# A change to a kernel

A Trainium2 kernel in raw Bass. Each change is traced through the code before it is run; then its result is given, and at the end why.

## The inputs

From the reference program:

~~~python
D_MODEL = 1024
BATCH = 1
SEQ = 512
DEPTH = 1
DEC_BATCH = 8
DEC_SEQ = 8
PAST_LEN = 4096
PAGE_SIZE = 128
HEAD_DIM = 64
N_HEADS_FOX = 8
N_HEADS_DIL = 8
DIL_PATTERNS = ((128, 1), (512, 4), (2048, 16))
N_GROUPS = len(DIL_PATTERNS)
D_FOX = N_HEADS_FOX * HEAD_DIM
D_DIL = N_HEADS_DIL * HEAD_DIM
D_FF = 4 * D_MODEL
ROPE_THETA = 10000.0
EPS = 1e-6
Q_BLOCK = 128
FORGET_BIAS_MIN = 2.0
FORGET_BIAS_MAX = 9.0
D_IN = 3 * D_FOX + N_HEADS_FOX + N_GROUPS * 3 * D_DIL + 2 * D_MODEL
kernel_name = "fox_dilated_gated_hybrid_step"
_drawn_inputs = setup_inputs
def setup_inputs(seed: int = 0) -> dict:
    key = jax.random.key(seed)
    ks = iter(jax.random.split(key, 32))
    nrm = lambda shape, scale=1.0: scale * jax.random.normal(next(ks), shape, jnp.float32)
    n_pages = PAST_LEN // PAGE_SIZE
    n_phys = -(-5 * DEC_BATCH * n_pages // 4)
    head_bias = jnp.linspace(FORGET_BIAS_MIN, FORGET_BIAS_MAX, N_HEADS_FOX, dtype=jnp.float32)
    inp = {}
    inp['x_prompt'] = nrm((BATCH, SEQ, D_MODEL))
    inp['x_sample'] = nrm((DEC_BATCH, DEC_SEQ, D_MODEL))
    inp['cache_fox_k'] = nrm((DEPTH, n_phys, PAGE_SIZE, N_HEADS_FOX, HEAD_DIM))
    inp['cache_fox_v'] = nrm((DEPTH, n_phys, PAGE_SIZE, N_HEADS_FOX, HEAD_DIM))
    inp['cache_fox_logf'] = jax.nn.log_sigmoid(head_bias + nrm((DEPTH, n_phys, PAGE_SIZE, N_HEADS_FOX), 0.5))
    for g, (w, _r) in enumerate(DIL_PATTERNS):
        inp['cache_win%d_kv' % (g + 1)] = nrm((DEPTH, DEC_BATCH, min(w, PAST_LEN), 2, N_HEADS_DIL, HEAD_DIM))
    inp['page_table'] = jax.random.permutation(next(ks), n_phys)[: DEC_BATCH * n_pages].reshape(
        DEC_BATCH, n_pages).astype(jnp.int32)
    inp['norm1_g'] = 1.0 + nrm((DEPTH, D_MODEL), 0.05)
    inp['w_in'] = nrm((DEPTH, D_MODEL, D_IN), D_MODEL ** -0.5)
    inp['b_forget'] = head_bias + nrm((DEPTH, N_HEADS_FOX), 0.1)
    inp['qn_fox_g'] = 1.0 + nrm((DEPTH, HEAD_DIM), 0.05)
    inp['kn_fox_g'] = 1.0 + nrm((DEPTH, HEAD_DIM), 0.05)
    inp['qn_dil_g'] = 1.0 + nrm((DEPTH, N_GROUPS, HEAD_DIM), 0.05)
    inp['kn_dil_g'] = 1.0 + nrm((DEPTH, N_GROUPS, HEAD_DIM), 0.05)
    inp['w_branch_a'] = nrm((DEPTH, D_FOX, D_MODEL), D_FOX ** -0.5)
    inp['w_branch_b'] = nrm((DEPTH, D_DIL, D_MODEL), D_DIL ** -0.5)
    inp['w_out'] = nrm((DEPTH, D_MODEL, D_MODEL), D_MODEL ** -0.5)
    inp['norm2_g'] = 1.0 + nrm((DEPTH, D_MODEL), 0.05)
    inp['w_up'] = nrm((DEPTH, D_MODEL, D_FF), D_MODEL ** -0.5)
    inp['w_down'] = nrm((DEPTH, D_FF, D_MODEL), D_FF ** -0.5)
    return inp
def setup_inputs(seed=0):
    import zlib
    import numpy as np
    out = dict(_drawn_inputs(seed))
    spreads = {}
    factors = {'qn_fox_g': 8.0, 'qn_dil_g': 8.0}
    for name, (base, spread) in spreads.items():
        noise = np.random.default_rng([zlib.crc32(name.encode()), seed]).standard_normal(out[name].shape)
        drawn = base * np.exp(spread * noise) if base else spread * noise
        out[name] = __import__('jax').numpy.asarray(drawn.astype(out[name].dtype))
    for name, factor in factors.items():
        out[name] = (out[name] * factor).astype(out[name].dtype)
    return out
~~~

## The kernel

This version passes the check below. Parts that the changes do not touch are left out, as marked.

~~~python
from contextlib import ExitStack
import numpy as np
import concourse.bass as bass
from concourse import mybir
F32 = mybir.dt.float32
F32R = mybir.dt.float32r
I32 = mybir.dt.int32
ALU = mybir.AluOpType
ACT = mybir.ActivationFunctionType
AX = mybir.AxisListType
P = 128
D_MODEL = 1024
SEQ = 512
DEC_BATCH = 8
DEC_SEQ = 8
# ... lines 16 to 18 left out
HEADS = 8
HEAD_DIM = 64
D_HEADS = HEADS * HEAD_DIM
PAIRS = HEADS // 2
DIL = ((128, 1), (512, 4), (2048, 16))
SETS = 1 + len(DIL)
# ... lines 25 to 35 left out
Q_TILES = SEQ // P
HT = HEADS * DEC_SEQ
# ... lines 38 to 42 left out
def tile_rows(t):
    return P if t < Q_TILES else N_SAMPLE
def products(t):
    return 3 if t < Q_TILES else 2
def project_tokens(nc, a, sem, ident):
    with ExitStack() as ctx:
# ... lines 49 to 134 left out
        def row_target(g, t, part):
            if t == Q_TILES:
# ... lines 137 to 148 left out
        def _(sp):
# ... lines 150 to 156 left out
            sp.dma_start(x_in[:, 0:Q_TILES, :], a["x_prompt"][0].rearrange("(t p) d -> p t d", p=P)).then_inc(x_loaded, 16)
            sp.dma_start(x_in[0:N_SAMPLE, Q_TILES, :], a["x_sample"].rearrange("b t d -> (b t) d")).then_inc(sample_loaded, 16)
# ... lines 159 to 173 left out
            sp.dma_start(a["fox_logf_prompt"][0, 0].rearrange("(t p) h -> p t h", p=P), logf[:, 0:Q_TILES, :]).then_inc(lf_stored, 16)
            sp.dma_start(a["fox_logf_sample"][0].rearrange("b t h -> (b t) h"), logf[0:N_SAMPLE, Q_TILES, :]).then_inc(lf_stored, 16)
# ... lines 176 to 186 left out
            for s in range(SETS):
                g = s - 1
                for c in range(3):
# ... lines 190 to 196 left out
                    for t in range(TILES + ROT_LATE):
                        if c and t < TILES:
                            sp.wait_ge(yt_done, 10 * s + 5 * (c - 1) + t + 3)
                            dst = (a["qt_s"], a["kt_s"])[c - 1][s, :, :, t * P:t * P + P].rearrange("q p n -> p q n")
                            sp.dma_start(dst, y_t[:, t, :].rearrange("p (q n) -> p q n", q=PAIRS)).then_inc(yt_stored, 16)
# ... lines 202 to 226 left out
        def _(gp):
            per = DEC_BATCH // LF_GROUPS
            for i in range(LF_GROUPS):
                gp.dma_start(page_col[:, i:i + 1], a["page_table"][i * per:(i + 1) * per].rearrange("b n -> (b n)").unsqueeze(1)).then_inc(idx_in, 16)
# ... lines 231 to 238 left out
            gp.memset(x_in[N_SAMPLE:, Q_TILES, :], 0.0).then_inc(pad_zeroed, 1)
            gp.wait_ge(pad_zeroed, 2)
            with gp.Fori(0, SETS) as s:
                gp.wait_ge(tables_done, 6 * s + 6)
                gp.wait_ge(rot_free, s + 1)
                for c in range(2):
                    for t in range(TILES):
# ... lines 246 to 248 left out
                        gp.tensor_tensor(heads[1], heads[0], rope_cg[:, c, t, :].unsqueeze(1).to_broadcast([P, HEADS, HEAD_DIM]),
                                         ALU.mult).then_inc(cos_done, 1)
# ... lines 251 to 253 left out
                        gp.tensor_tensor(y_rot[:, t, :], y_cos[:, slot, :], y_sin[:, slot, :], ALU.add).then_inc(rot_done, 1)
        @block.scalar
        def _(act):
            def split_hi(rounds, slot):
                act.wait_ge(slab_loaded[slot], 16 * rounds)
                act.activation(w_hi[:, slot, :], w_raw[:, slot, :], ACT.Copy).then_inc(slab_hi_done, 1)
            act.wait_ge(x_loaded, 16)
            for t in range(TILES):
                if t == Q_TILES:
# ... lines 263 to 269 left out
            act.activation(x_std[:], x_ss[:], ACT.Sqrt, scale=1.0 / D_MODEL, bias=eps_col[:]).then_inc(x_std_done, 1)
            for i in range(LF_GROUPS):
                act.wait_ge(lf_turned, i + 1)
                act.activation(lf_t[:, i], acc[:, 2 * i:2 * i + 2, :].rearrange("p a (h n) -> p (a h) n", n=P), ACT.Copy).then_inc(lf_kept, 1)
            act.wait_ge(wf_loaded, 16)
            act.activation(wf_hi[:], wf_raw[:], ACT.Copy).then_inc(wf_hi_done, 1)
            split_hi(1, 0)
            for u in range(2 * TILES):
# ... lines 278 to 280 left out
                act.activation(xn_hi[:, 4 * half:4 * half + 4, t * P:t * P + r],
                               tp[:, u % 2, :].rearrange("p (k n) -> p k n", k=4)[:, :, 0:r], ACT.Copy).then_inc(x_hi_done, 1)
            split_hi(1, 1)
            act.wait_ge(z_summed, 1)
            for h in range(2):
                act.activation(z_t[:, h * HALF_TOK:(h + 1) * HALF_TOK], acc[0:HEADS, h, 0:HALF_TOK], ACT.Copy).then_inc(z_copied, 1)
# ... lines 287 to 290 left out
            def turned_rows(s, c, t):
# ... lines 292 to 295 left out
                act.activation(y_t[:, t, :], tp[:, slot, :], ACT.Copy).then_inc(yt_done, 1)
            with act.Fori(0, SETS) as s:
                for c in range(3):
                    act.wait_ge(half_used, 3 * s + c + 1)
                    split_hi(3 * s + c + 2, 0)
                    for t in range(TILES):
# ... lines 302 to 304 left out
                        if c == 2:
# ... lines 306 to 308 left out
                            act.activation(v_raw[0:r, t, :], acc[0:r, t, :], ACT.Copy).then_inc(v_half if t == Q_TILES else v_copied, 1)
# ... lines 310 to 315 left out
                        act.activation(y_raw[0:r, slot, :], acc[0:r, t, :], ACT.Copy).then_inc(y_half if t == Q_TILES else raw_done, 1)
                        if t == Q_TILES:
# ... lines 318 to 323 left out
                        act.activation(y_std[:, slot, :], y_ss[:, slot, :], ACT.Sqrt, scale=1.0 / HEAD_DIM, bias=eps_col[:]).then_inc(std_done, 1)
# ... lines 325 to 335 left out
        def _(ve):
# ... lines 337 to 341 left out
            for i in range(LF_GROUPS):
                ve.wait_ge(lf_gathered, 16 * (i + 1))
                ve.tensor_reduce(page_sum[:, i, :], lf_rows[:, i], AX.X, ALU.add).then_inc(page_summed, 1)
# ... lines 345 to 348 left out
            for t in range(TILES):
                ve.scalar_tensor_tensor(out=x_in[:, t, :], in0=x_in[:, t, :], scalar=x_rstd[:, t:t + 1], in1=g1_row[:],
                                        op0=ALU.mult, op1=ALU.mult).then_inc(x_scaled, 1)
# ... lines 352 to 354 left out
            for u in range(2 * TILES):
# ... lines 356 to 359 left out
                if t == Q_TILES:
# ... lines 361 to 368 left out
            def keep_suffix(i):
                ve.wait_ge(sfx_summed, i + 1)
                ve.tensor_tensor(sfx[:, i], acc[:, 2 - 2 * i:4 - 2 * i, :].rearrange("p a (h n) -> p (a h) n", n=P),
                                 page_later[:, i, :].unsqueeze(2).to_broadcast([P, HEADS, P]), ALU.add).then_inc(sfx_kept, 1)
            keep_suffix(0)
            ve.wait_ge(z_turned, 1)
            ve.tensor_tensor(lz[:], tp[:, 0, 0:TILES * HEADS].rearrange("p (t h) -> p t h", t=TILES),
                             bf_row[:].unsqueeze(1).to_broadcast([P, TILES, HEADS]), ALU.add).then_inc(lz_step, 1)
            keep_suffix(1)
            ve.wait_ge(lz_step, 1)
            ve.scalar_tensor_tensor(out=lz_neg[:], in0=lz[:], scalar=-1.0, in1=lz[:], op0=ALU.mult, op1=ALU.min).then_inc(lz_step, 1)
            ve.wait_ge(lz_exp, 1)
            ve.tensor_scalar(lz_u[:], lz_e[:], 1.0, None, ALU.add).then_inc(lz_step, 1)
            ve.wait_ge(lz_step, 3)
            ve.scalar_tensor_tensor(out=lz_d[:], in0=lz_u[:], scalar=-1.0, in1=lz_e[:], op0=ALU.add, op1=ALU.subtract).then_inc(lz_step, 1)
            ve.reciprocal(lz_r[:], lz_u[:]).then_inc(lz_step, 1)
            ve.wait_ge(lz_step, 5)
            ve.tensor_tensor(lz_d[:], lz_d[:], lz_r[:], ALU.mult).then_inc(lz_step, 1)
# ... lines 387 to 391 left out
            ve.tensor_tensor(logf[:], lz[:], lz_d[:], ALU.add).then_inc(lz_step, 1)
            with ve.Fori(0, SETS) as s:
                for c in range(2):
                    scale = (float(HEAD_DIM) ** -0.5, 1.0)[c]
# ... lines 396 to 398 left out
                    for out, table, lo, glo, w in ((rope_cg, cos, 0, 0, HEAD_DIM), (rope_sg, sin, 0, H, H), (rope_sg, sin, H, 0, H)):
                        ve.scalar_tensor_tensor(out=out[:, c, :, lo:lo + w], in0=table[:, :, lo:lo + w], scalar=scale,
                                                in1=gr[:, :, glo:glo + w].to_broadcast([P, TILES, w]),
                                                op0=ALU.mult, op1=ALU.mult).then_inc(tables_done, 1)
                ve.wait_ge(tables_done, 6 * s + 6)
                for c in range(3):
                    split_lo(6 * s + 2 * c + 2, 0)
                    if c == 2:
                        ve.wait_ge(v_half, s + 1)
                        ve.tensor_tensor(v_raw[0:N_SAMPLE, Q_TILES, :], acc[N_SAMPLE:, Q_TILES, :], v_raw[0:N_SAMPLE, Q_TILES, :],
                                         ALU.add).then_inc(v_copied, 1)
                    for t in range(TILES):
# ... lines 411 to 413 left out
                        raw, sq, unit, sn = (z[:, slot, :].rearrange("p (h d) -> p h d", h=HEADS) for z in (y_raw, y_sq, y_unit, y_sin))
                        if t == Q_TILES:
                            ve.wait_ge(y_half, 2 * s + c + 1)
                            ve.tensor_tensor(y_raw[0:N_SAMPLE, slot, :], acc[N_SAMPLE:, t, :], y_raw[0:N_SAMPLE, slot, :], ALU.add).then_inc(y_whole, 1)
                        ve.wait_ge(sq_done, at + 1)
                        ve.tensor_reduce(y_ss[:, slot, :], sq, AX.X, ALU.add).then_inc(ss_done, 1)
# ... lines 420 to 422 left out
                        ve.tensor_tensor(unit, raw, y_rstd[:, slot, :].unsqueeze(2).to_broadcast([P, HEADS, HEAD_DIM]),
                                         ALU.mult).then_inc(unit_done, 1)
# ... lines 425 to 427 left out
                        for lo, other in ((0, H), (H, 0)):
                            last = ve.tensor_tensor(sn[:, :, lo:lo + H], unit[:, :, other:other + H],
                                                    rope_sg[:, c, t, lo:lo + H].unsqueeze(1).to_broadcast([P, HEADS, H]), ALU.mult)
# ... lines 431 to 435 left out
        def _(pe):
# ... lines 437 to 498 left out
            def turn(s, c, t):
# ... lines 500 to 502 left out
                for q in range(PAIRS):
# ... lines 504 to 522 left out
FOX, WIN = 0, 1
GROUP = 2 * P
N_GROUPS = (N_PAGES // 2, 8)
# ... lines 526 to 530 left out
FOX_COLS = PAST_LEN + DEC_SEQ
# ... lines 532 to 537 left out
def group_kind(i):
    return FOX if i < N_GROUPS[FOX] else WIN
def group_set(i):
    return 0 if i < N_GROUPS[FOX] else 1 + WIN_GROUPS[i - N_GROUPS[FOX]][0]
def group_tiles(i):
    return 2 if i < N_GROUPS[FOX] else WIN_GROUPS[i - N_GROUPS[FOX]][2]
def group_first(i):
    return i in (0, N_GROUPS[FOX])
def group_last(i):
    return i in (N_GROUPS[FOX] - 1, LAST)
# ... lines 548 to 551 left out
def group_col(i):
    return sum(group_width(n) for n in range(N_GROUPS[FOX] * group_kind(i), i))
def group_index(b, i):
    return b * PER_BATCH + i
def stream(eng, runs, length, *stages):
    def step(b, n):
        for behind, stage in stages:
            back, i = divmod(n - behind, length)
            at = b + back
            if isinstance(at, int) and not 0 <= at < runs:
                continue
            stage(at, i)
    for n in range(length):
        step(0, n)
    with eng.Fori(0, runs - 1) as before:
        for n in range(length):
            step(before + 1, n)
    for n in range(max(behind for behind, _ in stages)):
        step(runs, n)
def attend_sample(nc, a, sem, ident):
    with ExitStack() as ctx:
# ... lines 573 to 583 left out
        bias = sb("bias2", [HT, FOX_COLS])
        mask = sb("mask", [HT, WIN_COLS])
        qn_hi, qn_lo, kn_hi, kn_lo = (sb(n, [P, SETS, PAIRS, N_SAMPLE], F32R) for n in ("qn_hi", "qn_lo", "kn_hi", "kn_lo"))
# ... lines 587 to 589 left out
        kt_hi = sb("kt_hi", [P, KT_RING, PAIRS, GROUP + DEC_SEQ], F32R)
        kt_lo = sb("kt_lo", [P, KT_RING, PAIRS, GROUP + DEC_SEQ], F32R)
# ... lines 592 to 603 left out
        r_den = sb("r_den", [HT, 2])
# ... lines 605 to 608 left out
        o_t = sb("o_t", [P, 2, PAIRS, N_SAMPLE])
        early = v_raw[:].rearrange("p a i n -> p (a i n)")
        qn_raw, kn_raw = (early[:, at:at + SETS * PAIRS * N_SAMPLE].rearrange("p (s q n) -> p s q n", s=SETS, q=PAIRS)
                          for at in (0, SETS * PAIRS * N_SAMPLE))
        vs_raw = early[0:N_SAMPLE, 2 * SETS * PAIRS * N_SAMPLE:].rearrange("p (s n) -> p s n", s=SETS)
        vs_hi, vs_lo = (x[:].rearrange("p a i n -> p (a i) n")[0:N_SAMPLE, 0:SETS, :] for x in (vv_hi, vv_lo))
        ktp = ps("ktp", [P, 2, PAIRS, GROUP])
# ... lines 616 to 620 left out
        pages_in, in_small, queries_in, sample_v_in = sem("p2_pages_in"), sem("p2_small_in"), sem("p2_queries_in"), sem("p2_sample_v_in")
        bias_in = [sem(f"p2_bias_in{n}") for n in range(N_GROUPS[FOX] // 2)]
        bias_tail, new_summed, new_biased = sem("bias_tail"), sem("new_summed"), sem("new_biased")
        zeroed, wide_laid = sem("q_zeroed"), sem("lfn_laid")
# ... lines 625 to 633 left out
        den_done, r_den_done, o_low_done, o_sum_done, o_done, o_turned, o_out = (
            sem(n) for n in ("den_done", "r_den_done", "o_low_done", "o_sum_done", "o_done", "o_turned", "o_diag"))
# ... lines 636 to 641 left out
        def pieces(i):
            return 2 if group_kind(i) == FOX else 1
# ... lines 644 to 648 left out
        def _(sp):
            sp.dma_start(pages[:], a["page_table"].rearrange("b n -> (b n)").unsqueeze(0)).then_inc(pages_in, 16)
# ... lines 651 to 662 left out
            def load(what, cache, raw, slots, b, i):
                if group_kind(i) == FOX:
# ... lines 665 to 668 left out
                w, at, tiles = WIN_GROUPS[i - N_GROUPS[FOX]]
                rows = a["windows"][w][0, bass.ds(b, 1)].rearrange("a (m r) k h d -> m (a r) k (h d)", r=DIL[w][1])
                sp.dma_start(raw[:, i % RAW_RING, 0:tiles, :], rows[:, at:at + tiles, 0 if what == "K" else 1, :]).then_inc(slots[i % RAW_RING], 16)
            def load_keys(b, i):
# ... lines 673 to 675 left out
                if group_kind(i) == FOX and i % 2 == 0:
# ... lines 677 to 679 left out
                    src = a["sfx_s"][bass.ds(b, 1), :, cols].rearrange("a h n -> (a h) n").unsqueeze(1).to_broadcast([HEADS, DEC_SEQ, 2 * GROUP])
                    sp.dma_start(bias[:, cols], src).then_inc(bias_in[i // 2], 16)
                if isinstance(b, int) and b == 0 and i == 2:
                    for dst, src in ((lfn_raw[:], a["lf_s"][SEQ:N_TOK]), (new_tri[:], a["c_new_tri"]), (mask_new[:], a["c_mask_new"]), (mask[:], a["c_mask_win"])):
                        sp.dma_start(dst, src).then_inc(in_small, 16)
# ... lines 685 to 693 left out
            stream(sp, DEC_BATCH, PER_BATCH, (0, load_keys), (EXP_BEHIND, load_values))
            sp.wait_ge(o_out, 2 * DEC_BATCH + 1)
            for kind in (FOX, WIN):
# ... lines 697 to 699 left out
        def _(gp):
            gp.memset(q_st[:].bitcast(F32), 0.0).then_inc(zeroed, 1)
            gp.sem_inc(v_lo, PER_BATCH)
            def lay_queries(kind, b):
                sets = slice(0, 1) if kind == FOX else slice(1, SETS)
# ... lines 705 to 712 left out
            def per_batch(b, i):
# ... lines 714 to 718 left out
                if i == 0:
                    done(gp, k_scored, group_index(b, N_GROUPS[FOX] - 1) - PER_BATCH)
                    lay_queries(FOX, b)
                    done(gp, s_done, group_index(b, N_GROUPS[FOX] - 1) - PER_BATCH)
                    gp.tensor_copy(bias[:, PAST_LEN:], bias_new[:, bass.ds(b, 1), :].rearrange("p a n -> p (a n)")).then_inc(bias_tail, 1)
# ... lines 724 to 726 left out
            def values_lo(b, i):
# ... lines 728 to 739 left out
            gp.wait_ge(zeroed, 1)
            gp.wait_ge(parts_lo, 2)
            lay_queries(FOX, 0)
            lay_queries(WIN, 0)
            gp.wait_ge(in_small, 64)
            gp.tensor_copy(lfn_wide[:].rearrange("p (h t) -> p h t", t=DEC_SEQ),
                           lfn_raw[:].unsqueeze(2).to_broadcast([N_SAMPLE, HEADS, DEC_SEQ])).then_inc(wide_laid, 1)
            gp.wait_ge(new_biased, 1)
            gp.tensor_copy(bias[:, PAST_LEN:], bias_new[:, 0, :]).then_inc(bias_tail, 1)
            stream(gp, DEC_BATCH, PER_BATCH, (0, per_batch), (EXP_BEHIND, values_lo))
        @block.scalar
        def _(act):
# ... lines 752 to 754 left out
            for dst, src in ((qn_hi, qn_raw), (kn_hi, kn_raw)):
                act.activation(dst[:], src, ACT.Copy).then_inc(parts_hi, 1)
            def out_low(b, i):
# ... lines 758 to 762 left out
                act.activation(o_low[:], o_ps[HT:2 * HT, :], ACT.Copy).then_inc(o_low_done, 1)
            def exponentials(b, i):
# ... lines 765 to 768 left out
                act.activation(prob[:, i % PT_RING, 0:wide], scores[kind][:, at:at + wide], ACT.Exp,
                               bias=neg_mx[:, kind:kind + 1], accum_out=den_parts[:, i:i + 1]).then_inc(p_done, 1)
            def keys_hi(b, i):
                if isinstance(b, int) and b == 0 and i == 6:
                    act.wait_ge(sample_v_in, 16)
                    act.activation(vs_hi, vs_raw, ACT.Copy).then_inc(vs_hi_done, 1)
# ... lines 775 to 777 left out
                if group_new(i):
                    act.activation(kt_hi[:, slot, :, n:n + DEC_SEQ],
                                   kn_hi[:, group_set(i), :, bass.ds(b * DEC_SEQ, DEC_SEQ)].bitcast(F32), ACT.Copy)
                act.activation(kt_hi[:, slot, :, 0:n], ktp[:, i % 2, :, 0:n], ACT.Copy).then_inc(k_hi, 1)
            def values_hi(b, i):
# ... lines 783 to 787 left out
                act.activation(vv_hi[:, slot, 0:tiles, :], v_raw[:, i % RAW_RING, 0:tiles, :], ACT.Copy).then_inc(v_hi, 1)
            stream(act, DEC_BATCH, PER_BATCH, (OUT_BEHIND, out_low), (EXP_BEHIND, exponentials), (0, keys_hi), (EXP_BEHIND, values_hi))
        @block.vector
        def _(ve):
# ... lines 792 to 797 left out
            def keys_lo(b, i):
# ... lines 799 to 804 left out
                if isinstance(b, int) and b == 0 and i == 1:
                    ve.wait_ge(new_summed, 1)
                    ve.tensor_tensor(bias_new[:], s_ps[0:HT, 1, 0:N_SAMPLE].rearrange("p (b n) -> p b n", n=DEC_SEQ),
                                     mask_new[:].unsqueeze(1).to_broadcast([HT, DEC_BATCH, DEC_SEQ]), ALU.add).then_inc(new_biased, 1)
            def scores_low(b, i):
                wide, at = group_width(i), group_col(i)
                kind = group_kind(i)
                if group_kind(i) == FOX and i % 2 == 0:
                    ve.wait_ge(bias_in[i // 2], 16 * (b + 1))
                if i == N_GROUPS[FOX] - 1:
                    ve.wait_ge(bias_tail, b + 1)
                added = (bias if kind == FOX else mask)[:, at:at + wide]
                done(ve, k_scored, group_index(b, i))
                ve.tensor_tensor(s_tmp[:, i % 2, 0:wide], s_ps[HT:2 * HT, i % S_RING, 0:wide], added, ALU.add).then_inc(s_low, 1)
# ... lines 819 to 825 left out
            def scores_sum(b, i):
# ... lines 827 to 830 left out
                ve.tensor_tensor_reduce(out=scores[kind][:, at:at + wide], in0=s_ps[0:HT, i % S_RING, 0:wide], in1=s_tmp[:, i % 2, 0:wide],
                                        scale=1.0, scalar=-3.0e38, op0=ALU.add, op1=ALU.max, accum_out=mx_parts[:, i:i + 1]).then_inc(s_done, 1)
# ... lines 833 to 840 left out
            def maximum(b, i):
# ... lines 842 to 844 left out
                parts = mx_parts[:, N_GROUPS[FOX] * kind:i + 1]
# ... lines 846 to 848 left out
                ve.tensor_scalar(neg_mx[:, kind:kind + 1], mx[:, kind:kind + 1], -1.0, None, ALU.mult).then_inc(mx_neg[kind], 1)
            def denominator(b, i):
# ... lines 851 to 854 left out
                ve.tensor_reduce(den[:, kind:kind + 1], den_parts[:, N_GROUPS[FOX] * kind:i + 1], AX.X, ALU.add).then_inc(den_done, 1)
                ve.wait_ge(den_done, 2 * b + kind + 1)
                ve.reciprocal(r_den[:, kind:kind + 1], den[:, kind:kind + 1]).then_inc(r_den_done, 1)
            def out_rows(b, i):
# ... lines 859 to 863 left out
                ve.tensor_tensor(o_rows[:], o_ps[0:HT, :], o_low[:], ALU.add).then_inc(o_sum_done, 1)
                ve.wait_ge(o_sum_done, job + 1)
                ve.wait_ge(r_den_done, job + 1)
                ve.tensor_scalar(o_rows[:], o_rows[:], r_den[:, kind:kind + 1], None, ALU.mult).then_inc(o_done, 1)
            def out_diagonal(b, i):
# ... lines 869 to 872 left out
                view = pt_ps[:, O_AT:O_AT + PAIRS * 80].rearrange("p (q n) -> p q n", n=80)
# ... lines 874 to 877 left out
            stream(ve, DEC_BATCH, PER_BATCH, (1, keys_lo), (OUT_BEHIND, out_rows), (OUT_TURN_BEHIND, out_diagonal), (3, scores_low), (TURN_P_BEHIND, probs_hi), (3, scores_sum),
                   (TURN_P_BEHIND, probs_lo), (3, maximum), (TURN_P_BEHIND, denominator))
        @block.tensor
        def _(pe):
            for s in (k_turned, k_scored, p_turned, v_summed):
                pe.sem_inc(s, PER_BATCH)
            def turn_probs(b, i):
# ... lines 885 to 887 left out
                if i == OUT_TURN_BEHIND - TURN_P_BEHIND - 1 or i == N_GROUPS[FOX] + OUT_TURN_BEHIND - TURN_P_BEHIND - 1:
# ... lines 889 to 896 left out
            def turn_out(b, i):
# ... lines 898 to 904 left out
                for q in range(PAIRS):
                    last = pe.transpose(pt_ps[:, O_AT + q * HT:O_AT + (q + 1) * HT], o_rows[:, q * P:(q + 1) * P], ident[0:HT, 0:HT])
                last.then_inc(o_turned, 1)
            def turn_keys(b, i):
                arrived(pe, k_in, b, i)
                done(pe, k_lo, group_index(b, i) - 2)
                for n in range(group_tiles(i)):
                    for q in range(PAIRS):
# ... lines 913 to 917 left out
            def score(b, i):
# ... lines 919 to 925 left out
                lots = [(q_st[:, group_set(i), q * P:(q + 1) * P], x[:, i % KT_RING, q, 0:wide]) for q in range(PAIRS) for x in (kt_hi, kt_lo)]
# ... lines 927 to 929 left out
            def sum_values(b, i):
                slot = i % VV_RING
                if i == N_GROUPS[FOX] - 1:
# ... lines 933 to 943 left out
            stream(pe, DEC_BATCH, PER_BATCH, (OUT_TURN_BEHIND, turn_out), (0, turn_keys), (2, score), (TURN_P_BEHIND, turn_probs), (SUM_V_BEHIND, sum_values))
def key_tiles(s, qt):
    return list(range(max(0, qt - 1), qt + 1)) if s == 1 else list(range(qt + 1))
SET_ORDER = (0, 2, 1, 3)
CHUNKS = 2 * Q_TILES * SETS
SCORE_BEHIND, KEEP_BEHIND, EXP_P_BEHIND, RECIP_BEHIND, NORM_BEHIND = 4, 5, 6, 7, 8
TURN_BEHIND, LOW_BEHIND, WEIGH_BEHIND, COPY_BEHIND = 16, 17, 18, 19
# ... lines 951 to 953 left out
def bank_before(i):
    return next(back for back in range(1, CHUNKS) if (i - back) % CHUNKS % BANKS == i % BANKS)
def chunk_kind(i):
    return FOX if i % 4 == 0 else WIN
def unit_ends(i):
    return i % 4 in (0, 3)
def attend_prompt(nc, a, sem, ident):
    with ExitStack() as ctx:
# ... lines 962 to 966 left out
        for qt in range(Q_TILES):
            for s in SET_ORDER:
                s_at[qt, s] = s_cols
                s_cols += len(key_tiles(s, qt)) * P
        pt_step = [P if s == 1 else 3 * P for s in range(SETS)]
        pt_at, pt_cols = [], 0
        for s in range(SETS):
            pt_at.append(pt_cols)
            pt_cols += (Q_TILES - 1) * pt_step[s] + SEQ
        lf = sb("lf", [P, Q_TILES, HEADS])
        cum = sb("cum", [P, 2 * P])
        neg_c = sb("neg_c", [HEADS, SEQ])
        causal = sb("causal", [P, P])
# ... lines 980 to 982 left out
        v_raw = sb("v_raw3", [P, SETS, Q_TILES, P])
        bias = sb("bias", [P, 2, SEQ])
        bias_diag = sb("bias_diag", [P, 2, SEQ])
# ... lines 986 to 989 left out
        v_hi = sb("v_hi3", [P, SETS, Q_TILES, P], F32R)
        v_lo = sb("v_lo3", [P, SETS, Q_TILES, P], F32R)
# ... lines 992 to 994 left out
        neg_mx, den, r_den = (sb(n, [P, 2, Q_TILES]) for n in ("neg_mx3", "den3", "r_den3"))
# ... lines 996 to 1001 left out
        in_small, c_summed, c_copied, c_stored, zeroed = (sem(n) for n in ("in_small3", "c_summed", "c_copied", "c_stored", "q_zeroed3"))
        q_in, k_in, v_in = sem("p3_q_in"), sem("p3_k_in"), sem("p3_v_in")
        bias_in = [sem(f"bias_in3{hh}") for hh in range(2)]
        q_split_hi, q_split, k_split_hi, k_split, v_split_hi, v_split, bias_done = (
            sem(n) for n in ("q_split_hi3", "q_split3", "k_split_hi3", "k_split3", "v_split_hi3", "v_split3", "bias_done3"))
        scored, kept, mx_done, neg_done, exp_done, r_den_done, fox_normed, win_normed = (
# ... lines 1008 to 1011 left out
        N_SMALL = 16 * 4
        UNITS = CHUNKS // 2
# ... lines 1014 to 1016 left out
        def done(eng, s, index):
            eng.wait_ge(s, index + 1 + CHUNKS)
        def at_chunk(p, i):
            return CHUNKS * p + i
        def unit(p, i):
            return UNITS * p + i // 2
        def tiles_of(i):
            _, qt, s = chunk(i)
            return key_tiles(s, qt)
        def unit_probs(i):
            qt = i // 4 % 4
            if chunk_kind(i) == FOX:
                return probs[:, s_at[qt, 0]:s_at[qt, SET_ORDER[1]]]
            return probs[:, s_at[qt, SET_ORDER[1]]:s_at[qt + 1, 0] if qt + 1 < Q_TILES else s_cols]
        def turned_part(x, i):
            _, qt, s = chunk(i)
            tiles, step = tiles_of(i), pt_step[s]
            first = pt_at[s] + tiles[0] * step + qt * P
            if len(tiles) == 1:
                return x[:, first:first + P].unsqueeze(1)
            if step == P:
                return x[:, first:first + len(tiles) * P].rearrange("p (k n) -> p k n", n=P)
            whole = x[:, pt_at[s]:pt_at[s] + Q_TILES * step].rearrange("p (k n) -> p k n", n=step)
            if qt < 3:
                return whole[:, tiles[0]:tiles[-1] + 1, qt * P:(qt + 1) * P]
            shifted = x[:, pt_at[s] + P:pt_at[s] + P + Q_TILES * step].rearrange("p (k n) -> p k n", n=step)
# ... lines 1043 to 1045 left out
        def _(sp):
# ... lines 1047 to 1053 left out
            def load_bias(p, hh):
                src = a["lc_s"][bass.ds(2 * p + hh, 1)].rearrange("h n -> (h n)").partition_broadcast(P)
                sp.dma_start(bias[:, hh, :], src).then_inc(bias_in[hh], 16)
            def copy_windows(p):
                for g in (0, 1):
                    for i in range(2):
                        keep = DIL[g][0] - DEC_SEQ
                        dst = a["win_sample"][g][0, bass.ds(2 * p + i, 1), 0:keep].rearrange("b r k h d -> (b r) (k h d)")
                        src = a["windows"][g][0, bass.ds(2 * p + i, 1), DEC_SEQ:].rearrange("b r k h d -> (b r) (k h d)")
                        sp.dma_start(dst, src).then_inc(window_copied, 16)
            def store(p):
                sp.wait_ge(o_copied, 4 * p + 4)
                hold(sp)
                for kind in (FOX, WIN):
                    sp.dma_start(a["o_s"][kind, bass.ds(p, 1), :, 0:SEQ].rearrange("q p n -> p (q n)"), o_sb[:, kind, :]).then_inc(o_stored, 16)
                sp.wait_ge(o_stored, 32 * p + 32)
                hold(sp)
            sp.dma_start(lf[:], a["lf_s"][0:SEQ].rearrange("(t p) h -> p t h", p=P)).then_inc(in_small, 16)
            sp.dma_start(cum[:], a["c_cum"]).then_inc(in_small, 16)
            load_queries(0)
            load_keys(0)
            sp.dma_start(causal[:], a["c_causal"]).then_inc(in_small, 16)
            sp.dma_start(masks[:], a["c_masks"]).then_inc(in_small, 16)
            sp.wait_ge(c_copied, 1)
            sp.dma_start(a["lc_s"], neg_c[:]).then_inc(c_stored, 16)
            load_values(0)
            sp.wait_ge(c_stored, 16)
            for hh in range(2):
                load_bias(0, hh)
            with sp.Fori(0, PAIRS - 1) as p:
                sp.wait_ge(k_split, SETS * p + SETS)
                hold(sp)
                load_keys(p + 1)
                sp.wait_ge(q_split, 2 * p + 2)
                hold(sp)
                load_queries(p + 1)
                done(sp, kept, at_chunk(p, 12))
                hold(sp)
                load_bias(p + 1, 0)
                sp.wait_ge(v_split, p + 1)
                hold(sp)
                load_values(p + 1)
                done(sp, kept, at_chunk(p, 28))
                hold(sp)
                load_bias(p + 1, 1)
                copy_windows(p)
                store(p)
            copy_windows(PAIRS - 1)
            store(PAIRS - 1)
            sp.wait_ge(window_copied, 16 * 4 * PAIRS)
        @block.gpsimd
        def _(gp):
            for hh in range(2):
                other = slice(64 - 64 * hh, 128 - 64 * hh)
                for x in (q_hi, q_lo):
                    gp.memset(x[other, hh].bitcast(F32), 0.0).then_inc(zeroed, 1)
            def values_lo(p, i):
                if i == 18:
                    gp.wait_ge(v_split_hi, p + 1)
                    gp.tensor_tensor(v_lo[:], v_raw[:], v_hi[:].bitcast(F32), ALU.subtract).then_inc(v_split, 1)
            def normalise(p, i):
                if i % 4 != 3:
                    return
# ... lines 1117 to 1123 stand in the diff
            act.activation(neg_c[:], o_ps[0:HEADS, 0, :], ACT.Copy).then_inc(c_copied, 1)
            act.wait_ge(zeroed, 4)
            def split_inputs(p, i):
                if i in (0, 8):
                    hh = i // 8
                    rows = slice(64 * hh, 64 * hh + 64)
                    act.wait_ge(q_in, 16 * (p + 1))
                    done(act, scored, at_chunk(p, 16 * hh + 15) - CHUNKS)
                    act.activation(q_hi[rows, hh], q_raw[rows], ACT.Copy).then_inc(q_split_hi, 1)
                if 1 <= i <= SETS:
                    s = SET_ORDER[i - 1]
                    act.wait_ge(k_in, 16 * (p + 1))
                    done(act, scored, at_chunk(p, 28 + i - 1) - CHUNKS)
                    act.activation(k_hi[:, s], k_raw[:, s], ACT.Copy).then_inc(k_split_hi, 1)
                if i == 18:
                    act.wait_ge(v_in, 16 * SETS * (p + 1))
                    act.wait_ge(weighed, JOBS * p)
                    act.activation(v_hi[:], v_raw[:], ACT.Copy).then_inc(v_split_hi, 1)
            def exponentials(p, i):
                if not unit_ends(i):
                    return
# ... lines 1145 to 1150 stand in the diff
                if qt == 0:
                    act.wait_ge(weighed, JOBS * p + SETS * hh + i % 4 + 1 - SETS if not isinstance(p, int) else max(0, JOBS * p + SETS * hh + i % 4 + 1 - SETS))
                done(act, turned, at_chunk(p, i))
                act.activation(turned_part(pt_hi, i), t_ps[:, i % BANKS, 0:n].rearrange("p (k n) -> p k n", n=P), ACT.Copy).then_inc(turned_hi, 1)
            def outputs(p, i):
                hh, qt, s = chunk(i)
                if qt < Q_TILES - 1 or not unit_ends(i):
                    return
                kind, rows = chunk_kind(i), slice(64 * hh, 64 * hh + 64)
                if hh == 0 and kind == FOX:
# ... lines 1161 to 1167 stand in the diff
            ve.sem_inc(turned_lo, CHUNKS)
            ve.wait_ge(in_small, N_SMALL)
            def split_inputs(p, i):
                if i in (0, 8):
                    hh = i // 8
                    rows = slice(64 * hh, 64 * hh + 64)
                    ve.wait_ge(q_split_hi, 2 * p + hh + 1)
                    ve.tensor_tensor(q_lo[rows, hh], q_raw[rows], q_hi[rows, hh].bitcast(F32), ALU.subtract).then_inc(q_split, 1)
                if 1 <= i <= SETS:
                    s = SET_ORDER[i - 1]
                    ve.wait_ge(k_split_hi, SETS * p + i)
                    ve.tensor_tensor(k_lo[:, s], k_raw[:, s], k_hi[:, s].bitcast(F32), ALU.subtract).then_inc(k_split, 1)
            def keep(p, i):
                hh, qt, s = chunk(i)
# ... lines 1182 to 1190 stand in the diff
                    lots.append((qt * P, bias_diag[:, hh, qt * P:n]))
                else:
                    end = (2 * P, 2 * P + SEQ, 2 * P + 2 * SEQ)[s - 1]
                    lots = [(0, masks[:, end - n:end])]
                part = 0 if kind == FOX else i % 4 - 1
                done(ve, scored, at_chunk(p, i))
                done(ve, turned, at_chunk(p, i) - CHUNKS // 2)
                hold(ve)
                for k, (lo, added) in enumerate(lots):
                    wide = added.shape[1]
                    last = ve.tensor_tensor_reduce(out=probs[:, at + lo:at + lo + wide], in0=s_ps[:, i % BANKS, lo:lo + wide], in1=added,
                                                   scale=1.0, scalar=-3.0e38, op0=ALU.add, op1=ALU.max,
                                                   accum_out=mx_parts[:, kind, part + k:part + k + 1])
                last.then_inc(kept, 1)
            def maximum(p, i):
                if not unit_ends(i):
                    return
                kind, qt = chunk_kind(i), i // 4 % 4
                parts = 3 if kind == WIN else 2 if qt else 1
                done(ve, kept, at_chunk(p, i))
                ve.tensor_reduce(mx[:, kind:kind + 1], mx_parts[:, kind, 0:parts], AX.X, ALU.max).then_inc(mx_done, 1)
                ve.wait_ge(mx_done, unit(p, i) + 1)
                ve.tensor_scalar(neg_mx[:, kind, qt:qt + 1], mx[:, kind:kind + 1], -1.0, None, ALU.mult).then_inc(neg_done, 1)
            def denominators(p, i):
                if not unit_ends(i):
                    return
# ... lines 1217 to 1234 stand in the diff
            pe.sem_inc(scored, CHUNKS)
            pe.sem_inc(turned, CHUNKS)
            pe.wait_ge(in_small, N_SMALL)
            for m in range(Q_TILES):
                for j in range(m + 1):
                    x = cum[:, 0:P] if j == m else cum[:, P:2 * P]
                    last = pe.matmul(o_ps[0:HEADS, 0, m * P:(m + 1) * P], lf[:, j, :], x, start=(j == 0), stop=(j == m))
            last.then_inc(c_summed, 1)
            def score(p, i):
                hh, qt, s = chunk(i)
                tiles = tiles_of(i)
                if i % 16 == 0:
                    pe.wait_ge(q_split, 2 * p + hh + 1)
                if i < SETS:
                    pe.wait_ge(k_split, SETS * p + i + 1)
                done(pe, kept, at_chunk(p, i) - bank_before(i))
                cols = slice(tiles[0] * P, (tiles[-1] + 1) * P)
                for n, (q, k) in enumerate(((q_hi, k_hi), (q_lo, k_hi), (q_hi, k_lo))):
                    last = pe.matmul(s_ps[:, i % BANKS, 0:len(tiles) * P], q[:, hh, s, qt * P:(qt + 1) * P], k[:, s, cols], start=(n == 0), stop=(n == 2))
                last.then_inc(scored, 1)
            def turn(p, i):
                _, qt, s = chunk(i)
                if i % 4 == 0:
                    pe.wait_ge(fox_normed, UNITS // 2 * p + i // 4 + 1)
                if i % 4 == 1:
                    pe.wait_ge(win_normed, UNITS // 2 * p + i // 4 + 1)
                done(pe, turned_lo, at_chunk(p, i) - bank_before(i))
                hold(pe)
                for n in range(len(tiles_of(i))):
                    last = pe.transpose(t_ps[:, i % BANKS, n * P:(n + 1) * P], probs[:, s_at[qt, s] + n * P:s_at[qt, s] + (n + 1) * P], ident[:])
                last.then_inc(turned, 1)
            def weigh(p, i):
                hh, qt, s = chunk(i)
                kind = chunk_kind(i)
                if qt < Q_TILES - 1:
                    return
                if i == 12:
                    pe.wait_ge(v_split, p + 1)
                if i % 4 < 2:
                    pe.wait_ge(o_copied, 4 * p + 2 * hh + kind - 1 if not isinstance(p, int) else max(0, 4 * p + 2 * hh + kind - 1))
                done(pe, turned_lo, at_chunk(p, i))
                lots = []
                for kt in range(Q_TILES):
                    end = min(kt + 2, Q_TILES) if s == 1 else Q_TILES
                    at = pt_at[s] + kt * pt_step[s]
                    for v, x in ((v_hi, pt_hi), (v_lo, pt_hi), (v_hi, pt_lo)):
                        lots.append((slice(kt * P, end * P), v[:, s, kt, :], x[:, at + kt * P:at + end * P]))
                for n, (cols, v, x) in enumerate(lots):
                    last = pe.matmul(o_ps[:, kind, cols], v, x, start=(i % 4 < 2 and n == 0), stop=(unit_ends(i) and n == len(lots) - 1))
                last.then_inc(weighed, 1)
            stream(pe, PAIRS, CHUNKS, (SCORE_BEHIND, score), (TURN_BEHIND, turn), (WEIGH_BEHIND, weigh))
def finish(nc, a, sem, ident):
    with ExitStack() as ctx:
# ... lines 1288 to 1323 left out
        def _(sp):
# ... lines 1325 to 1335 left out
            for kind in (FOX, WIN):
                sp.dma_start(o_raw[:, kind * PAIRS:(kind + 1) * PAIRS, :], a["o_s"][kind].rearrange("q p n -> p q n")).then_inc(o_in, 16)
                if kind == FOX:
# ... lines 1339 to 1345 left out
            sp.dma_start(h[:, 0:Q_TILES, :], a["x_prompt"][0].rearrange("(t p) d -> p t d", p=P)).then_inc(x_in, 16)
            sp.dma_start(h[0:N_SAMPLE, Q_TILES, :], a["x_sample"].rearrange("b t d -> (b t) d")).then_inc(sample_in, 16)
# ... lines 1348 to 1370 left out
            for c in range(2):
                cols = slice(c * 512, c * 512 + 512)
                y = a["y_prompt"][0].rearrange("(t p) d -> p t d", p=P)
                for t in range(TILES):
                    sp.wait_ge(h_added, 10 * FF_GROUPS + 5 * c + t + 1)
                    dst = y[:, t, cols] if t < Q_TILES else a["y_sample"].rearrange("b t d -> (b t) d")[:, cols]
# ... lines 1377 to 1380 left out
        def _(gp):
            gp.memset(h[N_SAMPLE:, Q_TILES, :], 0.0).then_inc(pad_zeroed, 1)
# ... lines 1383 to 1388 left out
        def _(act):
            def slab_part(n, rounds, slot):
                act.wait_ge(slab_loaded[slot], 16 * rounds)
                act.activation(w_hi[:, slot, :], w_raw[:, slot, :], ACT.Copy).then_inc(slab_hi_done, 1)
            slab_part(0, 1, 0)
            for kind in (FOX, WIN):
                part = slice(kind * PAIRS, (kind + 1) * PAIRS)
                act.wait_ge(o_in, 32)
                act.activation(left_hi[:, part, 0:N_TOK], o_raw[:, part, :], ACT.Copy).then_inc(o_hi_done, 1)
                if kind == FOX:
                    slab_part(1, 1, 1)
            for f in range(KT):
                act.wait_ge(gated, f + 1)
                act.activation(right_hi[:, f, 0:N_TOK], first[:, f % 2, :], ACT.Copy).then_inc(mix_hi, 1)
# ... lines 1403 to 1410 left out
            def turned_hi(t):
                r = tile_rows(t)
                for u in (2 * t, 2 * t + 1):
                    act.wait_ge(hn_turned, u + 1)
                    act.activation(left_hi[:, 4 * (u % 2):4 * (u % 2) + 4, t * P:t * P + r],
                                   acc[:, 2 + u % 2, :].rearrange("p (k n) -> p k n", k=4)[:, :, 0:r], ACT.Copy).then_inc(hn_hi, 1)
            act.wait_ge(eps_set, 1)
            for t in range(TILES):
# ... lines 1419 to 1423 left out
                act.activation(std[:, t:t + 1], ss[:, t:t + 1], ACT.Sqrt, scale=1.0 / D_MODEL, bias=eps_col[:]).then_inc(std_done, 1)
# ... lines 1425 to 1427 left out
            with act.Fori(0, FF_GROUPS) as g:
# ... lines 1429 to 1432 left out
                for f in range(KT):
# ... lines 1434 to 1439 left out
                    act.activation(right_hi[:, f, 0:N_TOK], second[:, f % 2, :], ACT.Copy).then_inc(u_hi, 1)
# ... lines 1441 to 1445 left out
        def _(ve):
# ... lines 1447 to 1450 left out
            for kind in (FOX, WIN):
                part = slice(kind * PAIRS, (kind + 1) * PAIRS)
                ve.wait_ge(o_hi_done, kind + 1)
                ve.tensor_tensor(left_lo[:, part, 0:N_TOK], o_raw[:, part, :], left_hi[:, part, 0:N_TOK].bitcast(F32), ALU.subtract).then_inc(o_lo_done, 1)
            for f in range(KT):
# ... lines 1456 to 1459 left out
                for kind, out in ((FOX, first), (WIN, second)):
                    b = 4 * (f % 2) + 2 * kind
                    last = ve.tensor_tensor(by_half(out[:, f % 2, :]), acc[:, b:b + 2, 0:HALF_TOK], by_half(gates[:, f % 2, kind, :]), ALU.mult)
                last.then_inc(both_gated, 1)
                ve.wait_ge(both_gated, f + 1)
                ve.tensor_tensor(first[:, f % 2, :], first[:, f % 2, :], second[:, f % 2, :], ALU.add).then_inc(gated, 1)
                ve.wait_ge(mix_hi, f + 1)
                mixed_lo(f, first).then_inc(mix_lo, 1)
            def add(t, c, count, halves):
# ... lines 1469 to 1471 left out
                if t < Q_TILES:
                    ve.tensor_tensor(h[:, t, cols], h[:, t, cols], acc[:, bank, :], ALU.add).then_inc(h_added, 1)
                    return
                ve.tensor_tensor(h[0:r, t, cols], h[0:r, t, cols], acc[0:r, bank, :], ALU.add).then_inc(h_half, 1)
                ve.wait_ge(h_half, halves + c + 1)
                ve.tensor_tensor(h[0:r, t, cols], acc[r:, bank, :], h[0:r, t, cols], ALU.add).then_inc(h_added, 1)
# ... lines 1478 to 1487 left out
            for t in range(TILES):
                add(t, 0, 0, 0)
            ve.wait_ge(g2_in, 16)
            for t in range(TILES):
                add(t, 1, 0, 0)
# ... lines 1493 to 1498 left out
                ve.scalar_tensor_tensor(out=hn[:, t % 2, :], in0=h[:, t, :], scalar=rstd[:, t:t + 1], in1=g2_row[:],
                                        op0=ALU.mult, op1=ALU.mult).then_inc(hn_done, 1)
# ... lines 1501 to 1504 left out
            with ve.Fori(0, FF_GROUPS) as g:
                for f in range(KT):
                    ve.wait_ge(relu_done, 8 * g + f + 3)
                    ve.wait_ge(u_lo, 8 * g + f + 1)
                    ve.tensor_tensor(second[:, f % 2, :], first[:, f % 2, :], first[:, f % 2, :], ALU.mult).then_inc(u_squared, 1)
# ... lines 1510 to 1512 left out
                for c in range(2):
                    for t in range(TILES):
                        add(t, c, 10 * g + 10, 2 * g + 2)
        @block.tensor
        def _(pe):
            pe.sem_inc(relu_done, 2)
            for f in range(KT):
                for kind in (FOX, WIN):
# ... lines 1521 to 1527 left out
                    for k in range(4):
                        for i, (w, x) in enumerate(((w_parts[0], left_hi), (w_parts[1], left_hi), (w_parts[0], left_lo))):
                            for half in range(HALVES):
                                last = pe.matmul(acc[:, 4 * (f % 2) + 2 * kind + half, 0:HALF_TOK], w[:, k, :],
                                                 x[:, kind * PAIRS + k, half * HALF_TOK:(half + 1) * HALF_TOK],
# ... lines 1533 to 1596 left out
def rope_tables():
# ... lines 1598 to 1600 left out
    pos[:Q_TILES] = np.arange(SEQ).reshape(Q_TILES, P)
    pos[Q_TILES, :N_SAMPLE] = PAST_LEN + np.arange(N_SAMPLE) % DEC_SEQ
# ... lines 1603 to 1609 left out
def constants():
# ... lines 1611 to 1616 left out
    fill = lambda keep: np.where(keep, 0.0, NEG)
    new = np.arange(DEC_SEQ)
    win = []
    for at, (g, r, n) in enumerate(WIN_GROUPS):
# ... lines 1621 to 1624 left out
        if group_new(N_GROUPS[FOX] + at):
# ... lines 1626 to 1629 left out
    causal = fill(d >= 0)
    masks = [fill(d <= 0), causal]
# ... lines 1632 to 1634 left out
    out = dict(c_cum=cum, c_causal=causal, c_masks=np.concatenate(masks, 1), c_ident=np.eye(P), c_cos=cos, c_sin=sin, c_tri=tri, c_later=later,
# ... lines 1636 to 1649 left out
SCRATCH = dict(qt_s=(SETS, PAIRS, P, TOK_PAD), kt_s=(SETS, PAIRS, P, TOK_PAD), v_s=(SETS, N_TOK, D_HEADS),
               gate_s=(GATE_TILES, P, N_TOK), lf_s=(TOK_PAD, HEADS), o_s=(2, PAIRS, P, N_TOK), lc_s=(HEADS, SEQ),
# ... lines 1652 to 1677 left out
~~~

## The check

Each version is built for the chip and then run in the instruction-level simulator with its race detector on. The run must end, and the outputs must be finite and agree with the reference within bounds. A version can fail by a data race, a semaphore race, a deadlock, NaN or inf, wrong values, a read of memory that it has not written, or a refusal by the build. The simulator fills memory that was never written with NaN and refuses most reads of bytes that still belong to an earlier tile.

## Change 1, to the kernel above

~~~diff
--- before.py
+++ after.py
@@ -1117,7 +1117,15 @@
                 x, qt = unit_probs(i), i // 4 % 4
                 gp.wait_ge(r_den_done, unit(p, i) + 1)
                 gp.tensor_tensor(x, x, r_den[:, WIN, qt:qt + 1].to_broadcast([P, x.shape[1]]), ALU.mult).then_inc(win_normed, 1)
-            stream(gp, PAIRS, CHUNKS, (RECIP_BEHIND, normalise), (0, values_lo))
+            def diagonals(p, i):
+                if i % 16 == 0:
+                    hh = i // 16
+                    gp.wait_ge(bias_in[hh], 16 * (p + 1))
+                    gp.tensor_tensor(bias_diag[:, hh].rearrange("p (t n) -> p t n", n=P), bias[:, hh].rearrange("p (t n) -> p t n", n=P),
+                                     causal[:].unsqueeze(1).to_broadcast([P, Q_TILES, P]), ALU.add).then_inc(bias_done, 1)
+            gp.wait_ge(in_small, N_SMALL)
+            gp.wait_ge(zeroed, 4)
+            stream(gp, PAIRS, CHUNKS, (0, diagonals), (RECIP_BEHIND, normalise), (0, values_lo))
         @block.scalar
         def _(act):
             act.wait_ge(c_summed, 1)
@@ -1145,6 +1153,12 @@
                 x, kind, qt = unit_probs(i), chunk_kind(i), i // 4 % 4
                 act.wait_ge(neg_done, unit(p, i) + 1)
                 act.activation(x, x, ACT.Exp, bias=neg_mx[:, kind, qt:qt + 1], accum_out=den[:, kind, qt:qt + 1]).then_inc(exp_done, 1)
+            def normalise(p, i):
+                if i % 4:
+                    return
+                x, qt = unit_probs(i), i // 4 % 4
+                act.wait_ge(r_den_done, unit(p, i) + 1)
+                act.activation(x, x, ACT.Copy, scale=r_den[:, FOX, qt:qt + 1]).then_inc(fox_normed, 1)
             def turns_hi(p, i):
                 hh, qt, s = chunk(i)
                 n = len(tiles_of(i)) * P
@@ -1161,7 +1175,7 @@
                     act.wait_ge(o_stored, 32 * p)
                 act.wait_ge(weighed, JOBS * p + SETS * hh + i % 4 + 1)
                 act.activation(o_sb[rows, kind, :], o_ps[rows, kind, :], ACT.Copy).then_inc(o_copied, 1)
-            stream(act, PAIRS, CHUNKS, (EXP_P_BEHIND, exponentials), (TURN_BEHIND, turns_hi), (COPY_BEHIND, outputs), (0, split_inputs))
+            stream(act, PAIRS, CHUNKS, (EXP_P_BEHIND, exponentials), (NORM_BEHIND, normalise), (TURN_BEHIND, turns_hi), (COPY_BEHIND, outputs), (0, split_inputs))
         @block.vector
         def _(ve):
             ve.sem_inc(kept, CHUNKS)
@@ -1182,9 +1196,6 @@
                 kind, n = chunk_kind(i), len(tiles_of(i)) * P
                 at = s_at[qt, s]
                 if i % 16 == 0:
-                    ve.wait_ge(bias_in[hh], 16 * (p + 1))
-                    ve.tensor_tensor(bias_diag[:, hh].rearrange("p (t n) -> p t n", n=P), bias[:, hh].rearrange("p (t n) -> p t n", n=P),
-                                     causal[:].unsqueeze(1).to_broadcast([P, Q_TILES, P]), ALU.add).then_inc(bias_done, 1)
                     ve.wait_ge(bias_done, 2 * p + hh + 1)
                 if kind == FOX:
                     lots = [(0, bias[:, hh, 0:qt * P])] if qt else []
@@ -1217,18 +1228,12 @@
                 kind, qt = chunk_kind(i), i // 4 % 4
                 ve.wait_ge(exp_done, unit(p, i) + 1)
                 ve.reciprocal(r_den[:, kind, qt:qt + 1], den[:, kind, qt:qt + 1]).then_inc(r_den_done, 1)
-            def normalise(p, i):
-                if i % 4:
-                    return
-                x, qt = unit_probs(i), i // 4 % 4
-                ve.wait_ge(r_den_done, unit(p, i) + 1)
-                ve.tensor_scalar(x, x, r_den[:, FOX, qt:qt + 1], None, ALU.mult).then_inc(fox_normed, 1)
             def turns_lo(p, i):
                 n = len(tiles_of(i)) * P
                 ve.wait_ge(turned_hi, at_chunk(p, i) + 1)
                 ve.tensor_tensor(turned_part(pt_lo, i), t_ps[:, i % BANKS, 0:n].rearrange("p (k n) -> p k n", n=P),
                                  turned_part(pt_hi, i).bitcast(F32), ALU.subtract).then_inc(turned_lo, 1)
-            stream(ve, PAIRS, CHUNKS, (KEEP_BEHIND, keep), (KEEP_BEHIND, maximum), (RECIP_BEHIND, denominators), (NORM_BEHIND, normalise),
+            stream(ve, PAIRS, CHUNKS, (KEEP_BEHIND, keep), (KEEP_BEHIND, maximum), (RECIP_BEHIND, denominators),
                    (LOW_BEHIND, turns_lo), (0, split_inputs))
         @block.tensor
         def _(pe):
~~~

### Trace

1. The diff, in order.
 - Pool: adds `diagonals` at offset 0. It waits on `bias_in[hh]`, reads `bias[:, hh]` and `causal`, writes `bias_diag[:, hh]` and increments `bias_done`. It also adds waits on `in_small` and `zeroed`.
 - ACT: adds `normalise`, which waits on `r_den_done`, scales the FOX `probs` in place by `r_den[:, FOX, qt]` and increments `fox_normed`.
 - ACT stream: puts `normalise` at NORM_BEHIND = 8, after the exponentials at 6.
 - VE `keep`: loses the `bias_in` wait and the `bias_diag` write, and keeps the `bias_done` wait.
 - VE: loses `normalise`, in body and in stream.

2. Operands of `diagonals`. `bias[:, hh]` is [128, 512] viewed as [128, 4, 128]. `causal` is [128, 128], broadcast to [128, 4, 128]. The output has the same shape. All three come from `sb`, so Pool touches no PSUM. The add is elementwise, so each Q7 core stays on its own 16 partitions and no core reads what another core wrote.

3. First writers. `causal` arrives on `in_small`, where four DMAs give 64, and `gp.wait_ge(in_small, N_SMALL)` waits for 64. Two of those loads sit before and two after `load_keys(0)`, and none waits for a Pool instruction. `zeroed` takes 2 hh × 2 tensors = 4 increments, all issued before the wait. Neither wait can starve.

4. First trip, p=0, i=0. Pool waits for `bias_in[0]` ≥ 16. SP issues that load after `c_copied` and `c_stored`. ACT makes `c_copied` after `c_summed`, which PE makes after `in_small`. Pool's stream has no part in that chain. Pool then raises `bias_done` to 1, and VE `keep(0,0)` at its step 5 waits for 2·0+0+1 = 1. At i=16 `bias_done` becomes 2, and `keep(0,16)` waits for 2.

5. VE also reads `bias[:, hh, 0:qt * P]` directly, for qt ≥ 1, and its own `bias_in` wait is gone. Does anything still order the DMA before that read? Pool increments `bias_done` after its `bias_in` wait and its add, and `ve.wait_ge(bias_done, 2 * p + hh + 1)` stands at i%16 == 0, ahead of chunks 4, 8 and 12. The order is carried across.

6. Can Pool overwrite `bias_diag[:, 0]` for pair p+1 while VE reads it for pair p? Pool runs free at offset 0 and VE at 5. The readers are chunks 0, 4, 8 and 12. Pool needs `bias_in[0]` ≥ 16(p+2), and SP issues that load only after `done(sp, kept, at_chunk(p, 12))`. With p=0 this is `kept` ≥ 12+1+32 = 45, against a preload of 32, so thirteen chunks are kept. Half 1 has readers 16, 20, 24 and 28, and its load follows `at_chunk(p, 28)`. Both are ordered.

7. Does the new load overwrite `bias` while Pool still reads it? Pool's add comes before `bias_done`, VE's `keep` comes after that, and `kept` for chunk 12 or 28 comes before the load. The same chain puts each later `bias_in` increment behind Pool's earlier wait, so no foreign increment can meet that wait. `bias_done` has a single incrementing engine.

8. Pool deadlock, middle trip. At global step 32(p+1) Pool waits for `load_bias(p+1, 0)`. SP before it needs `k_split`, `q_split` (VE step 8 of p) and `kept` 12 (VE step 17 of p). All are earlier. For half 1, Pool waits at step 16 of p+1. SP needs `v_split` p+1, which Pool made at step 18 of p, and `kept` 28, at VE step 33, which is step 1 of p+1. `store(p)` comes after that load. For the load at Pool step 64, SP first needs `o_copied` 4p+4 from `outputs(p, 31)` at ACT step 50. Nothing up to there waits for Pool step 64. Last trip: in the tail `at` = PAIRS fails `0 <= at < runs`, so `diagonals` does not ask for a fifth bias.

9. ACT deadlock. At step n ACT waits for `r_den_done` of chunk n-8. VE makes it at step n-1 and there needs, besides `turned` of n-22 from PE step n-6:
 - `exp_done` of n-8, from ACT step n-2;
 - `scored` of n-6, from PE step n-2;
 - `bias_done`, from Pool step n-6 or earlier.
 VE's preceding work needs `turned_hi` of n-19 (ACT step n-3) and `q_split_hi` or `k_split_hi` from ACT step n-2 or earlier. PE up to step n-2 needs `fox_normed` of chunk n-18, from ACT step n-10. Nothing leads back to ACT step n.
 Concrete case: i=0 gets its exponential at ACT 6, reciprocal at VE 7, scaling at ACT 8 and turn at PE 16. The last, i=28, is scaled at step 36.

10. Counts. `fox_normed` rises once per i%4 == 0, so 8 per pair. PE waits for `UNITS // 2 * p + i // 4 + 1` = 8p+1 to 8p+8. For i=28, p=0, `unit` = 14, so `r_den_done` ≥ 15. FOX and WIN ends alternate as i//2 = 0, 1, 2, 3, which matches.

11. In-place scaling against the exponential. Does ACT read its own fresh output safely? `r_den_done` follows VE's `ve.wait_ge(exp_done, ...)`, so the exponential and its `accum_out` have completed before the Copy begins. A semaphore carries it, not queue order.

12. `r_den[:, FOX, qt]` used to be read on VE and is now read on ACT. The next write to that column is the reciprocal for chunk i+16, at VE step i+23. Before it, `keep(i+16)` at step i+21 waits for `turned` of i through `at_chunk(p, i) - CHUNKS // 2`. `turned` of i follows `fox_normed`, which follows the ACT read. The same chain guards VE's rewrite of `probs`. Stage i=16 to i=0 of the next pair gives the same distance of 16.

13. Legality of `act.activation(x, x, ACT.Copy, scale=r_den[...])`. The scale is [128, 1], and the Trainium skill's page "ScalarE: Activation LUTs" allows a per-partition pointer for scale, and places copy in every table set. Its tables page notes special Copy operand handling without details, which leaves a small doubt. Arithmetic is fp32 with one multiply, so the values match the old `tensor_scalar` closely.

14. `hold` has its body left out. The new stages call none, and neither did the removed VE ones. What it does for other waits is not visible.

15. Weighing. No wait goes unmet, every reused buffer has a chain to its last reader, and counts agree. The riskiest new access is Pool's early rewrite of `bias_diag`, five stages ahead of its reader. `done(sp, kept, at_chunk(p, 12))` and its twin for 28, ahead of the load that Pool waits for, close it. The remaining doubt is the Copy with a pointer scale and the unseen `hold`. The forecast is a pass.

Verdict before the run: it passes the check (chance of passing: 90 in 100).

### Result

The version passed the check.

## Why change 1 passed

A near version failed with a data race:

~~~text
RaceCondition: Serialization hazard (Pool instruction with Q7 core 0 writing SBUF partitions 64-79 then Pool instruction with Q7 core 4 writing SBUF partitions 64-79): the earlier instruction is Pool instruction #379 and engine Pool is only synchronized with Pool instructions through #377 when the current instruction issues; two Q7 cores both reading, or both writing, the same 16 SBUF partitions at the same time can corrupt data and hang the Pool engine (seen on trn2 hardware). Make the Pool engine wait for the earlier instruction's completion before it issues the current one.
Earlier instruction:
[cut]
~~~

From that version to this one:

~~~diff
--- before.py
+++ after.py
@@ -1125,4 +1125,5 @@
                                      causal[:].unsqueeze(1).to_broadcast([P, Q_TILES, P]), ALU.add).then_inc(bias_done, 1)
             gp.wait_ge(in_small, N_SMALL)
+            gp.wait_ge(zeroed, 4)
             stream(gp, PAIRS, CHUNKS, (0, diagonals), (RECIP_BEHIND, normalise), (0, values_lo))
         @block.scalar
~~~

The easiest place to break is between Pool's opening memsets and the first `diagonals`. For `hh` = 0 the memsets write `x[other, hh]` with `other` = 64 to 127. Cores are counted from the operand's start partition, so core 0 writes partitions 64-79. `bias_diag[:, hh]` starts at partition 0, so there core 4 writes 64-79. The tensors differ, but two cores write the same 16 partitions.

Without `gp.wait_ge(zeroed, 4)` the near version raced: core 0 then core 4, the earlier instruction #379, Pool synchronised only through #377. #379 is likely one of the two `hh` = 0 memsets. `gp.wait_ge(in_small, N_SMALL)` follows DMAs and proves nothing about Pool. The added wait counts all four memsets as complete.

The kernel before the change had no such wait on Pool. Its first later Pool compute was `normalise`, behind `r_den_done`. That chain runs through ACT's exponentials, and ACT had passed `act.wait_ge(zeroed, 4)`. `diagonals` at offset 0 comes before that chain.

The rule comes from the message. The Trainium skill's "GPSIMD Engine Reference" adds that consecutive Pool instructions are no barrier between cores.

On a chip. No chip run of this version is shown, and a pass in the simulator leaves that open.

The trace in hindsight. The pass rests on the buffer chains of steps 4 to 12, but the closest risk was not closed. Step 2 looked at `diagonals` alone: "each Q7 core stays on its own 16 partitions". That holds for start 0, but the step never compared it with the `hh` = 0 memsets, which start at 64. Step 3 counted `zeroed` correctly as 2 × 2 = 4, yet tested only whether the wait could starve, not what it protects. Step 15 ranked the `bias_diag` rewrite as riskiest. The pass settles, for the simulator only, step 13's doubt about Copy with a pointer scale and step 14's about the unseen body of `hold`.

To carry over. When a change puts a Pool instruction soon after others on Pool, compare the start partitions of their operands even where the tensors differ.
